# A change to a kernel

A Trainium2 kernel in Tile. Each change is traced through the code before it is run; then its result is given, and at the end why.

## The inputs

From the reference program:

~~~python
D_MODEL = 1024
BATCH = 1
SEQ = 256
DEPTH = 1
POOL_WINDOWS = (2, 4, 8, 16)
POOL_GROUPS = 4
POOL_GC = 64
POOL_W = POOL_GROUPS * POOL_GC
M_HEADS = 4
M_DH = 64
M_W = M_HEADS * M_DH
M_CONV = 4
M_CHUNK = 128
A_HEADS = 8
A_DH = 64
A_W = A_HEADS * A_DH
MOBA_BLOCK = 256
MOBA_TOPK = 3
Q_BLOCK = 128
MIX_W = POOL_W + M_W + A_W
OFF_MQK = POOL_W
OFF_MV = OFF_MQK + 2 * M_W
OFF_MO = OFF_MV + M_W
OFF_MI = OFF_MO + M_W
OFF_MF = OFF_MI + M_HEADS
OFF_A = OFF_MF + M_HEADS
IN_W = OFF_A + 3 * A_W
D_FF = 2816
FFN_CONV = 3
EPS = 1e-6
kernel_name = 'hybrid_pool_mlstm_moba_convffn'
_drawn_inputs = setup_inputs
def setup_inputs(seed: int = 0) -> dict:
    key = jax.random.key(seed)
    ks = jax.random.split(key, 18)
    nrm = jax.random.normal
    f32 = jnp.float32
    return {
        'x': nrm(ks[0], (BATCH, SEQ, D_MODEL), f32),
        'ln1_g': 1.0 + 0.02 * nrm(ks[1], (DEPTH, D_MODEL), f32),
        'w_in': nrm(ks[2], (DEPTH, D_MODEL, IN_W), f32) * D_MODEL ** -0.5,
        'pool_w': nrm(ks[3], (DEPTH, POOL_GROUPS, POOL_GC, POOL_GC), f32) * POOL_GC ** -0.5,
        'pool_scale': 1.0 + 0.1 * nrm(ks[4], (DEPTH, POOL_W), f32),
        'm_conv': nrm(ks[5], (DEPTH, M_CONV, 2 * M_W), f32) * M_CONV ** -0.5,
        'm_b_i': 0.1 * nrm(ks[6], (DEPTH, M_HEADS), f32),
        'm_b_f': jnp.linspace(3.0, 6.0, M_HEADS, dtype=f32)[None, :] + 0.01 * nrm(ks[7], (DEPTH, M_HEADS), f32),
        'm_norm_g': 1.0 + 0.02 * nrm(ks[8], (DEPTH, M_W), f32),
        'a_q_g': 1.0 + 0.02 * nrm(ks[9], (DEPTH, A_DH), f32),
        'a_k_g': 1.0 + 0.02 * nrm(ks[10], (DEPTH, A_DH), f32),
        'w_out': nrm(ks[11], (DEPTH, MIX_W, D_MODEL), f32) * MIX_W ** -0.5,
        'ln2_g': 1.0 + 0.02 * nrm(ks[12], (DEPTH, D_MODEL), f32),
        'w_up': nrm(ks[13], (DEPTH, D_MODEL, 2 * D_FF), f32) * D_MODEL ** -0.5,
        'ffn_conv': nrm(ks[14], (DEPTH, FFN_CONV, 2 * D_FF), f32) * FFN_CONV ** -0.5,
        'w_down': nrm(ks[15], (DEPTH, D_FF, D_MODEL), f32) * D_FF ** -0.5,
    }
def setup_inputs(seed=0):
    import zlib
    import numpy as np
    out = dict(_drawn_inputs(seed))
    spreads = {}
    factors = {'ln1_g': 3.854,
     'm_b_i': 195.212,
     'm_norm_g': 29.081,
     'a_q_g': 8.0,
     'a_k_g': 8.0,
     'ln2_g': 4.284}
    for name, (base, spread) in spreads.items():
        noise = np.random.default_rng([zlib.crc32(name.encode()), seed]).standard_normal(out[name].shape)
        drawn = base * np.exp(spread * noise) if base else spread * noise
        out[name] = __import__('jax').numpy.asarray(drawn.astype(out[name].dtype))
    for name, factor in factors.items():
        out[name] = (out[name] * factor).astype(out[name].dtype)
    return out
~~~

## The kernel

This version passes the check below. Parts that the changes do not touch are left out, as marked.

~~~python
from contextlib import ExitStack
import numpy as np
import concourse.bass as bass
import concourse.tile as tile
from concourse import mybir
from concourse._compat import with_exitstack
F32 = mybir.dt.float32
F32R = mybir.dt.float32r
BF16 = mybir.dt.bfloat16
AF = mybir.ActivationFunctionType
ALU = mybir.AluOpType
AX = mybir.AxisListType
P = 128
S = 256
D = 1024
KT = D // P
NT = S // P
# ... lines 18 to 21 left out
WIN = (2, 4, 8, 16)
# ... lines 23 to 35 left out
PLACE = {
# ... lines 37 to 41 left out
    7): 3.064854, ("sa", 1): 3.1, ("of", 0, 5): 3.25, ("of", 1, 5): 3.3, ("hi", 1, 0): 3.4, ("of", 0, 6): 3.45,
    ("lo", 1, 0): 3.5, ("hi", 1, 1): 3.55, ("lo", 1, 1): 3.6, ("of", 1, 6): 3.65, ("of", 0, 7): 3.7, ("of", 1,
    7): 3.75, ("sa", 2): 3.8, ("sa", 3): 3.85, ("hi", 1, 2): 3.9, ("lo", 1, 2): 3.92, ("h", 3): 3.934091, ("l",
    3): 3.95, ("hi", 1, 3): 4.667, "n1s": 5.06357, "sum": 5.16357, "setup": 5.29657, ("hi", 2, 0): 5.465431,
    "ld": 5.510634, ("lo", 1, 3): 5.56357, "n1g": 6.375886, "n1n": 6.376586, ("lo", 2, 0): 6.442435, ("hi", 2,
    1): 6.443135, ("of", 1): 6.502359, ("vi", 0): 6.667, ("lo", 2, 1): 6.702359, ("hi", 3, 0): 7.751561, ("vi",
    1): 7.8, ("lo", 3, 0): 9.2, ("of", 0): 9.4, "pg": 9.6, "ga": 9.8, "gain": 10.2, "gm": 10.4, "rbt":
    10.465689, "rb": 10.466389, "gs": 10.6, "bm": 10.8, ("hi", 3, 1): 11.2, ("lo", 3, 1): 11.4, ("hi", 4, 0):
    12.6, "br": 12.641628, ("hi", 5, 0): 12.657334, "gc": 12.8, ("hi", 4, 1): 12.891099, ("hi", 5, 1):
    12.891799, ("cz", "mq", 0): 13.25, ("lo", 4, 0): 13.5, ("cz", "mq", 1): 13.667496, "gco": 13.75, ("lo", 5,
    0): 14.5, ("cy", "mq", 0): 16.22563, ("hi", 6, 1): 16.431567, ("cy", "mq", 1): 16.681567, ("hi", 6, 0):
    16.900324, "gce": 17.336131, ("lo", 4, 1): 17.536131, ("ct", "mq", 0): 18.923608, ("lo", 6, 1): 19.123608,
    ("ct", "mq", 1): 19.333, ("lo", 5, 1): 19.356876, ("hi", 7, 0): 19.573608, ("cz", "mk", 0): 19.756439,
    ("hi", 7, 1): 19.974283, ("lo", 6, 0): 20.129047, ("cz", "mk", 1): 20.129747, ("cy", "mk", 0): 20.210096,
# ... lines 56 to 85 stand in the diff
    "B", 0): 42.929, ("ex", "B", 0): 43.2, ("pt", "A", 1, 1): 43.4, ("PT", "A", 1, 0): 43.6, ("av", "B", 1):
    44.066788, ("S", "B", 1): 44.121934, ("lo", 12, 0): 44.333, ("mx", "B", 1): 44.667, ("pt", "A", 1, 0): 45.5,
    ("av", "A", 1): 45.947298, ("O", "A", 0): 46.25, ("O", "A", 1): 46.375, ("hi", 14, 1): 46.625, ("lo", 14,
    1): 46.829552, ("lo", 12, 1): 46.875, ("ex", "B", 1): 48.333, ("dv", "B", 1): 48.667, ("oh", "A", 1):
    49.333, ("dv", "B", 0): 49.867136, ("ol", "A", 1): 50.077, ("da", "B", 1): 50.154, ("PT", "B", 1, 0):
    50.231, ("hi", 14, 0): 50.308, ("lo", 13, 1): 50.385, ("da", "B", 0): 50.462, ("PT", "B", 0, 0): 50.538,
    ("oh", "A", 0): 50.846, ("PT", "B", 0, 1): 50.905698, ("ol", "A", 0): 50.923, ("PT", "B", 1, 1): 50.982698,
    ("pt", "B", 0, 0): 51.1, ("lo", 14, 0): 51.169245, ("pt", "B", 1, 1): 51.2, ("pt", "B", 0, 1): 51.242237,
    ("pt", "B", 1, 0): 51.3, ("hi", 16, 0): 51.4, ("O", "B", 0): 51.6, ("lo", 16, 0): 51.7, ("hi", 15, 0):
    51.868274, ("O", "B", 1): 51.9, ("lo", 15, 0): 52.333, ("oh", "B", 0): 52.667, ("oh", "B", 1): 53.25, ("ol",
    "B", 1): 53.5, ("ol", "B", 0): 53.75, ("hi", 16, 1): 57.06196, ("hi", 15, 1): 58.81196, ("lo", 16, 1):
    59.06196, ("lo", 15, 1): 59.31196, "n2a": 61.227888, "n2t": 61.561888, "n2r": 62.144888, "n2f": 62.5, "n2e":
    62.75, "n2b": 63.05,
}
SPLITS = (4.6, 5.6, 7.6, 9.6, 10.6, 11.6, 12.6, 13.6, 14.6, 16.6)
IN_UNITS = ["of", "vi", "mq", "mk", "A0", "A1", "pool", "B0", "B1", "V0", "V1"]
PAIRS = {"A": ("akA", "aqA"), "B": ("akB", "aqB"), "V": ("avA", "avB")}
OUT_K = [0, 2, 4, 6]
N_IN = len(IN_UNITS)
N_OUT = len(OUT_K)
N_DOWN = D_FF // 256
U_OUT = N_IN
U_UP = U_OUT + N_OUT
# ... lines 109 to 115 stand in the diff
Q_MC = Q_G2 + KT
Q_PS = Q_MC + 16
Q_GQ = Q_PS + 2
Q_GK = Q_GQ + 1
Q_BI = Q_GK + 1
Q_BF = Q_BI + 1
Q_FC = Q_BF + 1
Q_END = Q_FC + 3 * 2 * NPAIR
@with_exitstack
def kernel_body(
    ctx: ExitStack,
    tc: tile.TileContext,
# ... lines 128 to 134 left out
):
    nc = tc.nc
    cpool = ctx.enter_context(tc.tile_pool(name="cpool", bufs=1))
    wpool = ctx.enter_context(tc.tile_pool(name="wpool", bufs=3))
    first_half = ExitStack()
    tpool = first_half.enter_context(tc.tile_pool(name="tpool", bufs=2))
    dpool = ctx.enter_context(tc.tile_pool(name="dpool", bufs=1, space=bass.MemoryType.DRAM))
    psum = ctx.enter_context(tc.tile_pool(name="psum", bufs=4, space=bass.MemoryType.PSUM))
    mix = ExitStack()
    psum_m = mix.enter_context(tc.tile_pool(name="psum_m", bufs=4, space=bass.MemoryType.PSUM))
    mpool = first_half.enter_context(tc.tile_pool(name="mpool", bufs=1))
    ctx.enter_context(tc.manual_schedule())
# ... lines 147 to 153 stand in the diff
        return psum.tile(shape, F32, tag="aux", name=name, bufs=4)
    hi_t, lo_t, raw_t, home = {}, {}, {}, {}
    more_raw = []
    def unit_cols(u):
        return UMAX if u < N_IN and IN_UNITS[u] in ("vi", "of") else 2048
    s_far, s_raw = {}, {}
    later = [(U_DOWN + i, x) for i in range(N_DOWN) for x in range(1 + (i in SEVEN))]
    def load(u, at=None):
        x = 0
        if u >= U_DOWN:
            if not later:
                return
            u, x = later.pop(0)
        n = 2048 if x else 3 * 512 if u - U_DOWN in SEVEN else unit_cols(u)
        raw = at
        if at is None:
            raw = wpool.tile([P, UMAX], F32, tag="raw", name=f"{('raw', 'sum')[x]}{u}", bufs=RAW_BUFS)
        home[u, x] = at
# ... lines 172 to 180 left out
    def split_hi(u, part, parts):
        if u not in hi_t:
            hi_t[u] = wpool.tile([P, SLOT], F32R, tag="hi", name=f"hi{u}", bufs=HL_BUFS)
        n = unit_cols(u)
        s = slice(part * n // parts, (part + 1) * n // parts)
        nc.scalar.activation(hi_t[u][:, s], raw_t[u][:, s], AF.Copy)
    def split_lo(u, part, parts):
        if u not in lo_t:
            lo_t[u] = wpool.tile([P, SLOT], F32R, tag="lo", name=f"lo{u}", bufs=HL_BUFS)
        n = unit_cols(u)
        s = slice(part * n // parts, (part + 1) * n // parts)
# ... lines 192 to 200 left out
    ones = mpool.tile([P, P], F32, name="ones")
    par = cpool.tile([P, Q_END], F32, name="par")
    con = mpool.tile([P, C_END], F32, name="con")
    nc.gpsimd.memset(ones, 1.0)
    nc.gpsimd.affine_select(ident, ones, [[-1, P]], ALU.is_equal, 0.0, base=0, channel_multiplier=1)
    head = [wpool.tile([P, UMAX], F32, tag="raw", name=f"head{q}", bufs=RAW_BUFS) for q in range(2)]
# ... lines 207 to 211 left out
        return blocks[k // 4][:, k % 4, S:]
    raw_t[1] = wpool.tile([P, UMAX], F32, tag="raw", name="raw1", bufs=RAW_BUFS)
    def first_load(p):
        a, b = PARTS[p]
        c = slice(KT * (a > 0) + HB * a, KT + HB * b)
        d = slice(KT * (0 < a < 4) + HB * (a % 4), KT * (a < 4) + HB * (a % 4 + b - a))
        nc.sync.dma_start(head[a // 4][:, d], xt[:, c])
    for p in range(len(PARTS)):
        first_load(p)
    for a in (0, 4):
        c = slice(a * UMAX // KT, (a + 4) * UMAX // KT)
        nc.sync.dma_start(raw_t[1][:, c], wg[:, c])
# ... lines 224 to 230 stand in the diff
    def table(name):
        nc.scalar.preload_act_table_set(name)
    def hi_lo(hi, lo, src):
        nc.scalar.activation(hi, src, AF.Copy)
        nc.vector.tensor_sub(lo, src, hi.bitcast(F32))
    def rsqrt(v, shape, tag):
        r = tpool.tile(shape, F32, tag=f"{tag}r0", name=f"{tag}r0")
        t = tpool.tile(shape, F32, tag=f"{tag}nt", name=f"{tag}nt")
        nc.scalar.activation(t, v, AF.Ln)
        nc.scalar.activation(r, t, AF.Exp, scale=-0.5)
        nc.vector.scalar_tensor_tensor(t, r, -0.5, r, op0=ALU.mult, op1=ALU.mult)
        nc.vector.tensor_mul(t, t, v)
# ... lines 243 to 247 left out
    def norm_square(t, c, parts, tag):
        if c == 0:
            sst[t] = tpool.tile([P, parts], F32, tag=f"ss{parts}", name=f"{tag}ss{t}")
# ... lines 251 to 253 left out
    def norm_sum(t, tag):
        ss = sst[t]
        v = tpool.tile([P, 1], F32, tag="ssv", name=f"{tag}v{t}")
# ... lines 257 to 260 left out
    def norm_apply(t, tag):
        r = rsqrt(sst[t], [P, 1], "row")
        xn = big(f"{tag}xn{t}")
        for c in range(2):
            s = slice(c * 512, c * 512 + 512)
# ... lines 266 to 272 left out
    def norm_transpose(t, tag):
        if t:
            up_t["r", t] = aux([P, 512], f"upr{t}")
        pts = [aux([P, 3, P], f"{tag}pt{t}_{b}") for b in range(3)]
# ... lines 277 to 279 left out
    def norm_evict(t, pts, g, ks=range(KT)):
        for k in [NORM_ORDER[i] for i in ks]:
            dh = h_hi[:, k, t * P:(t + 1) * P]
            dl = h_lo[:, k, t * P:(t + 1) * P]
            pt = pts[k // 3][:, k % 3, :]
            nc.scalar.activation(dh, pt, AF.Copy, scale=g[:, k:k + 1])
            nc.vector.scalar_tensor_tensor(dl, pt, g[:, k:k + 1], dh.bitcast(F32), op0=ALU.mult, op1=ALU.subtract)
# ... lines 287 to 296 left out
    def product_rows(u, dst, t, ks=range(KT)):
        hw, lw = operand(hi_t, u), operand(lo_t, u)
        ts_ = slice(t * P, (t + 1) * P)
        for two in zip(ks[::2], ks[1::2]):
            for k in two:
                nc.tensor.matmul(dst, h_hi[:, k, ts_], hw[:, k, :], start=k == 0, stop=False)
                nc.tensor.matmul(dst, h_lo[:, k, ts_], hw[:, k, :], start=False, stop=False)
            for k in two:
# ... lines 305 to 313 left out
    h_fb = wpool.tile([P, SLOT], F32, tag="hi", name="h_f", bufs=HL_BUFS)
    h_f = h_fb[:, :KT * S].rearrange("p (k c) -> p k c", c=S)
    sq1 = wpool.tile([P, SLOT], F32, tag="lo", name="sq1", bufs=HL_BUFS)[:, :KT * S]
    sqk = sq1.rearrange("p (k c) -> p k c", c=S)
    rb = mpool.tile([P, S], F32, name="rb")
# ... lines 319 to 321 left out
    def first_hi(q):
        ks = slice(*QUARTERS[q])
        nc.scalar.activation(h_hi[:, ks, :], h_f[:, ks, :], AF.Copy)
    def first_lo(q):
        ks = slice(*QUARTERS[q])
# ... lines 327 to 332 left out
    n1v = tpool.tile([P, NT], F32, tag="n1v", name="n1v")
    def first_square(q):
        ks = slice(*QUARTERS[q])
# ... lines 336 to 346 left out
    def first_factors():
        r = newton("n1")
        for t in range(NT):
            r_t[t] = r[:, t:t + 1]
            diag = mid(f"diag{t}", P)
# ... lines 352 to 358 left out
    def factors():
        nc.scalar.activation(rb, r_t["b"], AF.Copy)
    pieces = {}
    def put(key, f, *after, at=None):
        place = PLACE.get(key, at)
        if place is None:
            place = max(pieces[a][0] for a in after) + STEP
        for a in after:
            assert pieces[a][0] < place, (key, a)
        pieces[key] = (place, f, after)
    mix_hi = mpool.tile([P, KT, S], F32R, name="mix_hi")
    mix_lo = mpool.tile([P, KT, S], F32R, name="mix_lo")
    mask = mpool.tile([P, S], F32, name="mask")
    mb = mpool.tile([P, 3, 4, P], F32, name="mb")
    gg = mpool.tile([P, 1], F32, name="gg")
    v_aug = mpool.tile([P, NT, 4, 65], F32, name="v_aug")
    gates = mpool.tile([P, NT, 8], F32, name="gates")
    gm = mpool.tile([P, NT, 256], F32, name="gm")
    rows = mpool.tile([4, 2, S], F32, name="rows")
    cols = mpool.tile([P, NT, 8], F32, name="cols")
    av = mpool.tile([P, NT, 512], F32, name="av")
    ps_t, sb = {}, {}
# ... lines 381 to 388 left out
    def setup_gain():
        nc.vector.scalar_tensor_tensor(gg, pcol(Q_GQ), 0.125, pcol(Q_GK), op0=ALU.mult, op1=ALU.mult)
# ... lines 391 to 395 left out
    def bulk_pair(name, t, half):
# ... lines 397 to 402 left out
        dst, ts_ = ps_t[name[0], t], slice(t * P, (t + 1) * P)
# ... lines 404 to 418 left out
            nc.tensor.matmul(ps_t["of", t], h_f[:, k, t * P:(t + 1) * P], wk(k), start=k == 0, stop=k == KT - 1)
    def evict_of(t):
        ps = ps_t["of", t]
        nc.scalar.activation(gates[:, t, 4:8], ps[:, 256:260], AF.Copy, scale=r_t[t])
        nc.scalar.activation(gm[:, t, :], ps[:, :256], AF.Copy, scale=r_t[t])
    def evict_vi(t):
        ps = ps_t["vi", t]
        nc.scalar.activation(gates[:, t, 0:4], ps[:, 256:260], AF.Copy, scale=r_t[t])
        nc.scalar.activation(v_aug[:, t, :, :64], ps[:, :256].rearrange("p (h e) -> p h e", e=64), AF.Copy,
                             scale=r_t[t])
    def conv_z(name, j):
        z = tpool.tile([P, S], F32, tag="cz", name=f"{name}z{j}")
        nc.vector.tensor_mul(z, ps_t[name, j], rb)
        sb["z", name, j] = z
    def conv_y(name, j):
        y = mpool.tile([P, S], F32, name=f"{name}T{j}")
        nc.scalar.activation(y, sb["z", name, j], AF.Copy, scale=pcol(Q_MC + (0 if name == "mq" else 2) + j + 12))
        sb[name, j] = y
# ... lines 437 to 444 left out
    def sigmoids():
# ... lines 446 to 448 left out
        for key in QK:
            sb["sg", key] = mid("sg")
# ... lines 451 to 456 left out
    def guess(key, v, shape, tag):
        r = tpool.tile(shape, F32, tag=f"{tag}r0", name=f"{tag}r0")
        t = tpool.tile(shape, F32, tag=f"{tag}nt", name=f"{tag}nt")
        nc.scalar.activation(t, v, AF.Ln)
        nc.scalar.activation(r, t, AF.Exp, scale=-0.5)
# ... lines 462 to 468 left out
    def head_squares(name, t):
        sq = mid(f"{name}sq{t}")
        nc.scalar.activation(sq, ps_t[name, t], AF.Square, scale=r_t[t])
        sb["sq", name, t] = sq
    def head_sums(name, t):
        if t == 0:
            sb["ss", name] = tpool.tile([P, NT, 4], F32, tag=name[:2] + "ss", name=f"{name}ss")
# ... lines 476 to 482 left out
    def evict_q(name, t):
        q = mid(f"{name}{t}")
        nc.scalar.activation(q, ps_t[name, t], AF.Copy, scale=r_t[t])
# ... lines 486 to 493 left out
    def evict_k(g, t):
        k = mid(f"kn{g}{t}")
# ... lines 496 to 499 left out
    def qk_t(name):
        pt = aux([P, 2, S], f"{name}T")
        for j in range(2):
            for t in range(NT):
                nc.tensor.transpose(pt[:, j, t * P:(t + 1) * P], sb["row", name, t][:, j * P:(j + 1) * P], ident)
        ps_t["T", name] = pt
    def qk_out(name, j):
        y = mpool.tile([P, S], F32, name=f"{name}T{j}")
        nc.scalar.activation(y, ps_t["T", name][:, j, :], AF.Copy, scale=gg if name[1] == "k" else 1.0)
        sb[name, j] = y
    def evict_av(name, t):
        c = 256 * (name == "avB")
        nc.scalar.activation(av[:, t, c:c + 256], ps_t[name, t], AF.Copy, scale=r_t[t])
# ... lines 513 to 520 left out
    def gate_logs():
        fa = mid("fa")[:4, :]
        nc.scalar.activation(fa, ps_t["pg"][:, 1, :], AF.Abs, bias=b_f)
        nc.scalar.activation(fa, fa, AF.Exp, scale=-1.0)
        nc.scalar.activation(fa, fa, AF.Ln, bias=1.0)
        sb["fa"] = fa
    def gate_min():
        sb["mn"] = mid("mn")[:4, :]
        nc.vector.tensor_scalar(sb["mn"], ps_t["pg"][:, 1, :], b_f, 0.0, op0=ALU.add, op1=ALU.min)
    def gate_scans():
        mr = mid("mr", 384)[:4, :]
        nc.vector.tensor_tensor_scan(gc, sb["mn"], sb["fa"], 0.0, op0=ALU.add, op1=ALU.subtract)
        nc.vector.scalar_tensor_tensor(ar, ps_t["pg"][:, 0, :], b_i, gc, op0=ALU.add, op1=ALU.subtract)
        nc.vector.tensor_tensor_scan(mr[:, P:], ar, ar, 0.0, op0=ALU.max, op1=ALU.max)
        nc.vector.tensor_copy(mr[:, :P], mr[:, S:])
        nc.vector.tensor_add(gc, gc, mr[:, P:])
        sb["mr"] = mr
    def spread_max():
        sb["far"] = dpool.tile([3, 4, P], F32, name="far")
        nc.sync.dma_start(sb["far"].rearrange("b h c -> h b c"), sb["mr"].rearrange("h (b c) -> h b c", c=P))
# ... lines 541 to 551 left out
    def gate_cols_exp():
        nc.scalar.activation(cols[:, :, 4:8], ps_t["mcols"][:, :, 4:8], AF.Exp, scale=-1.0)
    def decay(h):
        e = mb[:, :, h, :]
        nc.scalar.activation(e[:, 1:], e[:, 1:], AF.Exp, bias=cols[:, 0, h:h + 1], scale=-1.0)
        nc.scalar.activation(e[:, 0], e[:, 0], AF.Exp, bias=cols[:, 1, h:h + 1], scale=-1.0)
        sb["wt", h] = e
    def mscore_t(j):
        for half in range(2):
            ps_t["mS", 2 * j + half] = aux([P, 3, P], f"mS{2 * j + half}")
        q, k = sb["mq", j], sb["mk", j]
        for s, o in ((0, slice(1, 3)), (1, 0)):
            for half in range(2):
                hs = slice(64 * half, 64 * half + 64)
                nc.tensor.matmul(ps_t["mS", 2 * j + half][:, o], k[hs, s * P:(s + 1) * P], q[hs, s * P:],
                                 start=True, stop=True)
    def mscore(h):
        e = sb["wt", h]
        nc.vector.scalar_tensor_tensor(e, ps_t["mS", h], 0.125, e, op0=ALU.mult, op1=ALU.mult)
    def mnum_t(t):
        pn = aux([P, 4, 65], f"num{t}")
        for h in range(4):
            e = sb["wt", h]
# ... lines 575 to 580 left out
    def mnum(t):
        pn = ps_t["num", t]
        num, den = pn[:, :, :64], pn[:, :, 64]
        rho = tpool.tile([P, 4], F32, tag="rho", name=f"rho{t}")
# ... lines 585 to 587 left out
        hm = mid(f"hm{t}").rearrange("p (h e) -> p h e", e=64)
        nc.vector.tensor_tensor(hm, num, rho.unsqueeze(2).to_broadcast([P, 4, 64]), op=ALU.mult)
        sb["hm", t] = hm
    def mnum_squares(t):
        sq = mid(f"hsq{t}").rearrange("p (h e) -> p h e", e=64)
        nc.scalar.activation(sq, sb["hm", t], AF.Square)
        sb["hsq", t] = sq
    def mnum_sums(t):
        v = tpool.tile([P, 4], F32, tag="hv", name=f"hv{t}")
# ... lines 597 to 599 left out
    def mnum_guess(t):
        guess(("hm", t), sb["hv", t], [P, 4], "hm")
    def mnorm(t):
        hm, r = sb["hm", t], newton(("hm", t))
        nc.vector.tensor_tensor(hm, hm, r.unsqueeze(2).to_broadcast([P, 4, 64]), op=ALU.mult)
        hf = hm.rearrange("p h e -> p (h e)")
        nc.vector.tensor_mul(hf, hf, gm[:, t, :])
        sb["hf", t] = hf
    def mout_t(t):
        pt = aux([P, 2, P], f"hmT{t}")
        for j in range(2):
            nc.tensor.transpose(pt[:, j, :], sb["hf", t][:, j * P:(j + 1) * P], ident)
        ps_t["hmT", t] = pt
    def out_hi(dst, key):
        nc.scalar.activation(mix_hi[dst], ps_t[key], AF.Copy)
    def out_lo(dst, key):
        nc.vector.tensor_sub(mix_lo[dst], ps_t[key], mix_hi[dst].bitcast(F32))
    spans = ((0, slice(0, P)), (1, slice(P, 384)))
    def score_t(g, j):
        q, k = sb["aq" + g, j], sb["ak" + g, j]
        pss = [aux([P, 384], f"S{g}{j}{half}") for half in range(2)]
        for o, t in ((slice(0, P), slice(0, P)), (slice(P, 384), slice(P, S))):
            for half in range(2):
                hs = slice(64 * half, 64 * half + 64)
                nc.tensor.matmul(pss[half][:, o], q[hs, t], k[hs, :t.stop], start=True, stop=True)
        ps_t["S", g, j] = pss
    def prob_max(g, j):
        pss, rq = ps_t["S", g, j], sb["rq", g]
        mx = tpool.tile([P, 2, NT], F32, tag="mx", name=f"mx{g}{j}")
        pr = big(f"pr{g}{j}")[:, :768].rearrange("p (h c) -> p h c", c=384)
        sb["pr", g, j] = pr
        for half in range(2):
            for t, s in spans:
                nc.vector.tensor_tensor_reduce(pr[:, half, s], pss[half][:, s], mask[:, P - P * t:], 1.0, 3 * NEG,
                                               op0=ALU.add, op1=ALU.max, accum_out=mx[:, half, t:t + 1])
        for half in range(2):
            nc.vector.scalar_tensor_tensor(mx[:, half, :], mx[:, half, :], -1.0, rq[:, :, 2 * j + half],
                                           op0=ALU.mult, op1=ALU.mult)
        sb["mx", g, j] = mx
    def prob_exp(g, j):
        pr, rq, mx = sb["pr", g, j], sb["rq", g], sb["mx", g, j]
        sm = tpool.tile([P, 2, NT], F32, tag="sm", name=f"sm{g}{j}")
        for half in range(2):
            for t, s in spans:
                nc.scalar.activation(pr[:, half, s], pr[:, half, s], AF.Exp, bias=mx[:, half, t:t + 1],
                                     scale=rq[:, t, 2 * j + half:2 * j + half + 1],
# ... lines 646 to 652 left out
    def prob_div_act(g, j):
        pr, sm = sb["pr", g, j]
        for t, s in spans:
            nc.scalar.activation(pr[:, 0, s], pr[:, 0, s], AF.Copy, scale=sm[:, 0, t:t + 1])
    def probs_t(g, j, half):
        pr = sb["pr", g, j][0]
        pt = aux([P, 384], f"PT{g}{j}{half}")
        for c in range(0, 384, P):
            nc.tensor.transpose(pt[:, c:c + P], pr[:, half, c:c + P], ident)
        ps_t["PT", g, j, half] = pt
    def probs_sb(g, j, half):
        p = mid(f"pts{g}{j}{half}", 384)
        if half:
            nc.vector.tensor_copy(p, ps_t["PT", g, j, half])
        else:
            nc.scalar.activation(p, ps_t["PT", g, j, half], AF.Copy)
        sb["PT", g, j, half] = p
    def attn_t(g, j):
        tix = 2 * (g == "B") + j
        po = aux([P, S], f"O{g}{j}")
        for s in range(2):
            for half in range(2):
                hd = slice((2 * tix + half) * 64, (2 * tix + half) * 64 + 64)
                o, pts = po[64 * half:64 * half + 64, :], sb["PT", g, j, half]
                if s == 0:
                    nc.tensor.matmul(o, av[:, 0, hd], pts[:, :S], start=True, stop=False)
                else:
# ... lines 680 to 701 stand in the diff
        nc.tensor.matmul(py, con[:, C_PW + j * P:C_PW + (j + 1) * P], sb["pld", j], start=True, stop=True)
        ps_t["ply", j] = py
    def pool_hi(j):
        nc.scalar.activation(mix_hi[:, j, :], ps_t["ply", j], AF.Copy, scale=pcol(Q_PS + j))
    def pool_lo(j):
        nc.vector.scalar_tensor_tensor(mix_lo[:, j, :], ps_t["ply", j], pcol(Q_PS + j),
                                       mix_hi[:, j, :].bitcast(F32), op0=ALU.mult, op1=ALU.subtract)
    acc = {}
    def rows_product(u, lhs, kk, first, last, t, cs=(0, 1), ks=(0, 1), sub=(0, 512)):
        hw = hi_t[u][:, :2048].rearrange("p (k c) -> p k c", c=D)
        lw = lo_t[u][:, :2048].rearrange("p (k c) -> p k c", c=D)
        tok = slice(t * P, (t + 1) * P)
# ... lines 714 to 725 left out
    def residual(t, c):
        s = slice(c * 512, c * 512 + 512)
        nc.vector.tensor_add(xs[:, t, s], acc[t, c], xs[:, t, s])
    def do(f, *a):
        return lambda: f(*a)
    NP = len(PARTS)
    for p in range(NP):
        put(("f", p), do(first_full, p), at=2 * p - 11)
        for t in range(NT):
            put(("of", t, p), do(of_rows, t, p), ("f", p), *([("of", t, p - 1)] if p else []),
                *([("of", 0, p)] if t else [("of", 1, p - 1)] if p else []), at=2 * p - 9.5 + 0.2 * t)
    for q in range(4):
        f = [("f", p) for p in range(*QUARTERS[q])]
        put(("h", q), do(first_hi, q), *f, at=2 * q - 8.5)
        put(("l", q), do(first_lo, q), ("h", q), at=2 * q - 8)
    for q in range(4):
        put(("hi", 1, q), do(split_hi, 1, q, 4), at=(-0.5, 0, 4.4, 4.5)[q])
        put(("lo", 1, q), do(split_lo, 1, q, 4), ("hi", 1, q), at=(0.5, 1, 4.45, 4.55)[q])
    for q in range(4):
        put(("sq", q), do(first_square, q), at=2 * q - 8.45)
    put("ld", next_loads, ("of", 1, NP - 1), *((n, q) for n in ("h", "l", "sq") for q in range(4)), at=0.5)
    for n in range(4):
        put(("sa", n), do(first_add, n),
            *((("sq", 2 * n), ("sq", 2 * n + 1)) if n < 2 else (("sa", 0), ("sa", 1)) if n == 2 else (("sa", 2),)),
            at=(-5.5, -1.2, -1, 3.94)[n])
    put("n1s", first_sums_t, ("sa", 3), at=4.55)
    put("sum", first_mean, "n1s", at=4.65)
    n = 4
    done, part = {}, {}
    for name in IN_UNITS[1:]:
        two = name[0] in PAIRS
        f = bulk_pair if two else bulk_rows if name == "vi" else bulk_cols
        order = [(0, 0), (0, 1), (1, 0), (1, 1)]
        for j, half in sorted(order, key=lambda o: o[::-1]) if two or name == "vi" else order:
            put(("b", n), do(f, name, j, half), at=n)
            for m in PAIRS[name[0]] if two else (name,):
# ... lines 762 to 765 left out
    for i, t in OUT_ORDER:
        for k in range(2):
            put(("b", n), do(w_out, i, t, k), at=n)
            done["wo", i, t] = ("b", n)
            n += 1
    for c in range(2):
        for i in (2, 3):
            for k in range(2):
                put(("b", n), do(w_out, i, 1, k, (c,)), at=n)
# ... lines 775 to 777 left out
    for u in range(2, U_UP + 2):
        for q in range(2):
            at = SPLITS[h] if h < len(SPLITS) else SPLITS[-1] + 2 * (h - len(SPLITS) + 1)
            put(("hi", u, q), do(split_hi, u, q, 2), at=at)
            put(("lo", u, q), do(split_lo, u, q, 2), ("hi", u, q), at=at + 1)
            h += 1
    put("n1g", lambda: guess("n1", n1v, [P, NT], "n1"), "sum", at=4.7)
    put("n1n", do(first_factors), "n1g", at=4.8)
# ... lines 786 to 788 left out
        put(("of", t), do(evict_of, t), "n1n", ("of", t, NP - 1))
        put(("vi", t), do(evict_vi, t), "n1n", done["vi", t])
    put("setup", setup, at=8.2)
    put("gain", setup_gain, at=8.2)
    put("pg", gates_t, ("of", 0), ("of", 1), ("vi", 0), ("vi", 1))
    put("ga", gate_logs, "pg")
    put("gm", gate_min, "pg")
    put("gs", gate_scans, "ga", "gm")
    put("bm", spread_max, "gs")
    put("br", spread_back, "bm", "setup")
    put("gc", gate_cols_t, "gs")
    put("gco", gate_cols, "gc")
# ... lines 801 to 807 stand in the diff
        for j in range(2):
            put(("cz", name, j), do(conv_z, name, j), "rb", done[name, j])
            put(("cy", name, j), do(conv_y, name, j), ("cz", name, j))
            put(("ct", name, j), do(conv_taps, name, j), ("cy", name, j))
    put("sig", sigmoids, ("of", 0), ("of", 1), *(("ct", *k) for k in QK))
    for k in QK:
        put(("si", k), do(silu, k), "sig")
    for t in range(NT):
        put(("gg", t), do(gate_gain, t), "sig")
    for h in range(4):
        put(("wt", h), do(decay, h), "br", "gco")
    for j in range(2):
        put(("mS", j), do(mscore_t, j), ("si", ("mq", j)), ("si", ("mk", j)))
        for h in (2 * j, 2 * j + 1):
            put(("me", h), do(mscore, h), ("mS", j), ("wt", h))
    for t in range(NT):
        put(("mN", t), do(mnum_t, t), *(("me", h) for h in range(4)), ("vi", 0), ("vi", 1), "setup")
        put(("md", t), do(mnum, t), ("mN", t), "gce")
        put(("mq2", t), do(mnum_squares, t), ("md", t))
        put(("mr", t), do(mnum_sums, t), ("mq2", t))
        put(("ml", t), do(mnum_guess, t), ("mr", t))
        put(("mn", t), do(mnorm, t), ("ml", t), ("gg", t))
        put(("mT", t), do(mout_t, t), ("mn", t))
        dst = (slice(None), slice(2, 4), slice(t * P, (t + 1) * P))
        put(("mh", t), do(out_hi, dst, ("hmT", t)), ("mT", t))
        put(("mlo", t), do(out_lo, dst, ("hmT", t)), ("mh", t))
    for g in "AB":
        for name in ("ak" + g, "aq" + g):
            for t in range(NT):
                put(("hq", name, t), do(head_squares, name, t), "n1n", done[name, t])
                put(("hs", name, t), do(head_sums, name, t), ("hq", name, t))
                if name[1] == "q":
                    put(("qe", name, t), do(evict_q, name, t), "n1n", done[name, t])
            put(("hm", name), do(head_mean, name), ("hs", name, 0), ("hs", name, 1))
            put(("hg", name), do(head_guess, name), ("hm", name))
        put(("kn", g), do(k_norm, g), ("hg", "ak" + g))
        for t in range(NT):
            put(("ke", g, t), do(evict_k, g, t), ("kn", g))
        put(("qn", g), do(q_norm, g), ("hg", "aq" + g))
        put(("kT", g), do(qk_t, "ak" + g), ("ke", g, 0), ("ke", g, 1))
        put(("qT", g), do(qk_t, "aq" + g), ("qe", "aq" + g, 0), ("qe", "aq" + g, 1))
        for j in range(2):
            put(("ko", g, j), do(qk_out, "ak" + g, j), ("kT", g), "gain")
            put(("qo", g, j), do(qk_out, "aq" + g, j), ("qT", g))
        for j in range(2):
            put(("S", g, j), do(score_t, g, j), ("ko", g, j), ("qo", g, j), "setup")
            put(("mx", g, j), do(prob_max, g, j), ("S", g, j), ("qn", g))
            put(("ex", g, j), do(prob_exp, g, j), ("mx", g, j))
            put(("dv", g, j), do(prob_div, g, j), ("ex", g, j))
            put(("da", g, j), do(prob_div_act, g, j), ("dv", g, j))
            for half in range(2):
                put(("PT", g, j, half), do(probs_t, g, j, half), ("dv", g, j) if half else ("da", g, j))
                put(("pt", g, j, half), do(probs_sb, g, j, half), ("PT", g, j, half))
# ... lines 861 to 863 left out
    for g in "AB":
        for j in range(2):
            tix = 2 * (g == "B") + j
            dst = (slice(None), 4 + tix, slice(None))
            put(("O", g, j), do(attn_t, g, j), ("pt", g, j, 0), ("pt", g, j, 1), ("av", g, 0), ("av", g, 1))
# ... lines 869 to 878 left out
    made = ((("pll", 0), ("pll", 1)), (("mlo", 0), ("mlo", 1)), (("ol", "A", 0), ("ol", "A", 1)),
            (("ol", "B", 0), ("ol", "B", 1)))
    for n in range(4, n_end):
        if n < 8:
            half = part[n][1]
            need(("b", n), *(("lo", 1, q) for q in range(2 * half, 2 * half + 2)),
                 *(("l", q) for q in range(2 * half + 2)))
        elif n < 44:
            need(("b", n), ("lo", *part[n]))
        elif n < 56:
            i, t = OUT_ORDER[(n - 44) // 2]
            need(("b", n), ("lo", U_OUT + i, n % 2), *(made[i][t:t + 1] if i == 1 else made[i]))
# ... lines 891 to 896 left out
    put("n2a", lambda: [norm2_add(0, 0), norm2_add(0, 1), norm_scale(0, "n2")], done["wo", 3, 0],
        at=n_end - 4 + 0.5)
    put("n2t", do(norm2_transpose, 0), "n2a", at=n_end - 2 + 0.3)
    put("n2e", lambda: norm_evict(0, n2[0], g2), "n2t", at=n_end - 2 + 0.5)
    put("n2r", do(residual, 1, 0), ("b", n_end - 5), "n2a", at=n_end - 2 + 0.4)
    put("n2f", do(split_hi, U_UP + 2, 0, 4), ("hi", U_UP + 1, 1), at=n_end - 1 + 0.4)
    put("n2b", do(norm_square, 1, 0, 2, "n2"), "n2r", "n2e", at=n_end - 1 + 0.5)
# ... lines 904 to 906 left out
    def up_rows(t, ks):
        if t == 0 and ks[0] == 0:
            up_t["r", t] = mm([P, 512], f"upr{t}")
        ts_ = slice(t * P, (t + 1) * P)
# ... lines 911 to 917 left out
    def up_rows_out(t):
        up_r[t] = a_sv[:, 2 * t:2 * t + 2, :].rearrange("p j t -> p (j t)")
        nc.scalar.activation(up_r[t], up_t["r", t], AF.Copy)
# ... lines 921 to 940 left out
    fpool = ctx.enter_context(tc.tile_pool(name="fpool", bufs=1))
# ... lines 942 to 944 left out
    slot = {2 * i + k: 2 * n + k for n, i in enumerate(SEVEN) for k in range(2)}
    upool = ctx.enter_context(tc.tile_pool(name="upool", bufs=1))
    def pair(name):
        return upool.tile([P, 2 * S], F32, tag="pair", name=name, bufs=3)
    def one(name):
        return upool.tile([P, S], F32, tag="one", name=name, bufs=4)
    for n in range(MORE_RAW):
        more_raw.append(upool.tile([P, 2048], F32, name=f"more_raw{n}"))
# ... lines 953 to 963 left out
    psum_u = ctx.enter_context(tc.tile_pool(name="psum_u", bufs=2, space=bass.MemoryType.PSUM))
    def up(i, half):
        u = U_UP + i
        w = operand((hi_t, lo_t)[half], u)
        if half == 0:
            up_t[i] = psum_u.tile([P, 2, 2 * S], F32, tag="up", name=f"up{i}", bufs=2)
# ... lines 970 to 977 left out
    def up_sum(i):
        ps = up_t[i]
        zl = pair(f"zl{i}").rearrange("p (j t) -> p j t", t=S)
        nc.scalar.activation(zl, ps[:, :, S:], AF.Copy)
# ... lines 982 to 984 left out
    def up_last(i):
        for j in range(2):
            n = 10 + 2 * i + j
            y_t[i, j] = one(f"fy{i}{j}") if i > 1 else a_sv[:, n, :]
            nc.scalar.activation(y_t[i, j], up_t[i][j], AF.Copy, scale=pcol(Q_FC + i + NPAIR * j + 4 * NPAIR))
# ... lines 990 to 1002 left out
    def up_out_hi(i):
        n = P if i in slot and i % 2 == 0 else S
        nc.scalar.activation(a_hi[:, i, :n], y_t[i, 1][:, :n], AF.Copy)
# ... lines 1006 to 1010 left out
    def far_step(i, n):
        b = w[U_DOWN + i].rearrange("p (b c) -> p b c", c=512)
        at, src, block = ((slice(0, 1), b, 0), (slice(1, 3), b, 2), (slice(3, 4), b, 1), (slice(0, 2), b, 3),
                          (slice(2, 3), s_far[i], 0), (slice(3, 4), s_far[i], 2))[n]
        nc.gpsimd.dma_start(s_far[i][:, at, :], src[:, block:block + 1, :].to_broadcast([P, at.stop - at.start, 512]),
# ... lines 1016 to 1096 left out
    def down_seven(i):
        if i == SEVEN[0]:
            for a, b in ((1, 5), (6, 7)):
                m = psum_u.tile([P, 2, 2 * S], F32, tag="up", name=f"m{a}{b}", bufs=2)
# ... lines 1101 to 1108 left out
    def half_hl(h, l, src, s):
        nc.scalar.activation(h[:, s], src, AF.Copy)
        nc.vector.tensor_sub(l[:, s], src, h[:, s].bitcast(F32))
    def sums(i):
        u = U_DOWN + i
        raw, s = raw_t[u], s_raw[i]
        hi_t[u], p_hi[i] = (wpool.tile([P, SLOT], F32R, tag="hi", name=f"{n}{u}", bufs=HL_BUFS) for n in ("hi", "ph"))
        lo_t[u], p_lo[i] = (wpool.tile([P, SLOT], F32R, tag="lo", name=f"{n}{u}", bufs=HL_BUFS) for n in ("lo", "pl"))
# ... lines 1117 to 1119 left out
        halves = slice(0, 768), slice(768, 1536)
        if d:
            d[0]()
        nc.scalar.activation(hi_t[u][:, halves[0]], raw[:, halves[0]], AF.Copy)
        nc.vector.tensor_sub(lo_t[u][:, halves[0]], raw[:, halves[0]], hi_t[u][:, halves[0]].bitcast(F32))
        yield
        nc.scalar.activation(hi_t[u][:, halves[1]], raw[:, halves[1]], AF.Copy)
# ... lines 1127 to 1134 left out
        half_hl(p_hi[i], p_lo[i], s[:, :D], slice(0, D))
        hi_lo(*s_hl[i], a_sv[:, 2 * n:2 * n + 2, :].rearrange("p k t -> p (k t)"))
        half_hl(p_hi[i], p_lo[i], s[:, D:2048], slice(D, 2 * D))
        load_next(u, 1)
        yield
    def prepare(i):
        if i in SEVEN:
            for _ in sums(i):
# ... lines 1143 to 1146 left out
    def combine():
        x = [[xs[:, t, c * 512:c * 512 + 512] for c in range(2)] for t in range(NT)]
        m1, v = pair("m1"), pair("mv")
        nc.scalar.activation(m1, m_t[1], AF.Copy)
# ... lines 1151 to 1158 left out
    def finish(t, c, sub=(0, 512), queue=nc.sync):
        s = slice(c * 512 + sub[0], c * 512 + sub[1])
# ... lines 1161 to 1165 left out
    first = sums(SEVEN[0])
# ... lines 1167 to 1177 left out
    for i in range(N_DOWN):
        pairs.append(pairs[-1] + 1 + (i in SEVEN))
    ready = 3
    for i in range(LAST[0]):
        while ready < N_DOWN and pairs[ready + 1] - HL_BUFS <= pairs[i]:
# ... lines 1183 to 1200 left out
    for h, (sub, queue) in enumerate((((0, 256), nc.scalar), ((256, 512), nc.sync))):
        acc[1, 1] = psum_u.tile([P, 2, 2 * S], F32, tag="up", name=f"tail{h}", bufs=2)[:, 0]
# ... lines 1203 to 1205 left out
def _units(w_in, w_out, w_up, w_down):
    off = {"mq": 256, "mk": 512, "aqA": 1288, "aqB": 1544, "akA": 1800, "akB": 2056, "avA": 2312, "avB": 2568,
# ... lines 1208 to 1214 left out
    w = np.zeros((N_UNITS, P, 2048), np.float32)
    for u, n in enumerate(IN_UNITS):
        if n in off:
            w[u] = cols(w_in[:, off[n]:off[n] + 256])
        elif n[0] in PAIRS:
            r = slice(512 * int(n[1]), 512 * int(n[1]) + 512)
            w[u] = quad(np.concatenate([w_in[r, off[m]:off[m] + 256] for m in PAIRS[n[0]]], 1))
    wf = np.concatenate([w_in[:, 1024:1280], w_in[:, 1284:1288]], 1)
    wg = cols(np.concatenate([w_in[:, 768:1024], w_in[:, 1280:1284]], 1))
    for i, kk in enumerate(OUT_K):
        w[U_OUT + i] = rows(w_out[kk * P:(kk + 2) * P])
    up = [np.concatenate([w_up[:, i * P:(i + 1) * P], w_up[:, D_FF + i * P:D_FF + (i + 1) * P]], 1)
          for i in range(NPAIR)]
    for i in range(2):
        w[U_UP + i] = quad(np.concatenate(up[:2], 1)[512 * i:512 * i + 512])
# ... lines 1230 to 1236 left out
def _params(v):
    p = np.zeros((P, Q_END), np.float32)
    p[:, Q_G2:Q_G2 + KT] = v["ln2_g"][0].reshape(KT, P).T
    p[:, Q_MC:Q_MC + 16] = v["m_conv"][0].reshape(16, P).T
    p[:, Q_PS:Q_PS + 2] = v["pool_scale"][0].reshape(2, P).T
    p[:64, Q_GQ] = p[64:, Q_GQ] = v["a_q_g"][0]
    p[:64, Q_GK] = p[64:, Q_GK] = v["a_k_g"][0]
    p[:4, Q_BI] = v["m_b_i"][0]
    p[:4, Q_BF] = v["m_b_f"][0]
    p[:, Q_FC:Q_FC + 6 * NPAIR] = v["ffn_conv"][0].reshape(6 * NPAIR, P).T
    return p
def _xt(v, wf):
    b = np.concatenate([v["x"][0].T.reshape(KT, P, S), wf.reshape(KT, P, HB - S)], 2)
    return np.ascontiguousarray(np.concatenate([v["ln1_g"][0].reshape(KT, P).T,
# ... lines 1251 to 1261 stand in the diff
    return c
def kernel(**inputs):
    import concourse.bacc as _bacc
    import concourse.tile as _tile
    from concourse.bass_utils import run_bass_kernel_spmd as _run
    v = {k: np.asarray(a) for k, a in inputs.items()}
    w, wf, wg = _units(v["w_in"][0], v["w_out"][0], v["w_up"][0], v["w_down"][0])
    arrays = {
        "in_x": v["x"][0], "in_w": w, "in_wg": wg, "in_xt": _xt(v, wf), "in_params": _params(v),
        "in_consts": _consts(v),
    }
    nc = _bacc.Bacc("TRN2", target_bir_lowering=False, num_devices=1)
    args = [nc.dram_tensor(n, a.shape, F32, kind="ExternalInput").ap() for n, a in arrays.items()]
    args.append(nc.dram_tensor("out_y", (S, D), F32, kind="ExternalOutput").ap())
# ... lines 1276 to 1279 left out
~~~

## The check

Each version is built for the chip and then run in the instruction-level simulator with its race detector on. The run must end, and the outputs must be finite and agree with the reference within bounds. A version can fail by a data race, a semaphore race, a deadlock, NaN or inf, wrong values, a read of memory that it has not written, or a refusal by the build. The simulator fills memory that was never written with NaN and refuses most reads of bytes that still belong to an earlier tile. Tile gives a tile its slot at its first write; tiles of one tag take their slots in the order in which the code first writes them, while other ready work may be reordered; a deadlock over slots is found when the kernel is built. The race detector takes semaphore waits and drains, with what follows from them, as order. Queue order serves between TensorE's matmuls and transposes, except in the row-tile case below; on another engine it does not order a compute instruction's write after an earlier compute instruction's read, whatever the distance. It also counts as data races, when nothing orders them, two engines on one PSUM bank and 32-partition quadrant, reads included; two matmuls from different row tiles of one tiling mode into one bank and quadrant; and two Pool instructions in which different Q7 cores both read or both write the same 16 partitions, the cores being counted from each operand's start partition. A wait on an engine's compute instruction covers its earlier compute instructions. Most reads of SBUF or PSUM bytes last written under another tensor's name are refused, padding included.

## Change 1, to the kernel above

~~~diff
--- before.py
+++ after.py
@@ -56,30 +56,30 @@
     ("cy", "mk", 1): 20.553096, ("ct", "mk", 0): 21.286, ("ct", "mk", 1): 21.429, "sig": 21.571, ("hi", 8, 0):
     21.695816, ("lo", 7, 0): 21.696516, ("si", ("mk", 0)): 21.76009, ("si", ("mq", 0)): 21.857, ("hq", "akA",
     0): 22.557677, ("si", ("mk", 1)): 22.558377, ("si", ("mq", 1)): 22.649106, ("lo", 7, 1): 22.667, ("gg", 1):
-    23.363106, "bs": 23.429, ("wt", 3): 23.571, ("wt", 2): 23.714, ("gg", 0): 24.714, ("hq", "aqA", 1):
-    24.820418, ("hq", "akA", 1): 24.857, ("plz", 0): 25.071, ("mS", 0): 25.143, ("wt", 0): 25.280511, ("hq",
-    "aqA", 0): 25.281211, ("hs", "akA", 0): 25.319364, ("qe", "aqA", 0): 25.338098, ("mS", 1): 25.357, ("hs",
-    "akA", 1): 25.429, ("hm", "akA"): 25.5, ("hg", "akA"): 25.571, ("qe", "aqA", 1): 25.740981, ("me", 2):
-    25.786, ("me", 0): 25.801288, ("kn", "A"): 25.857, ("ke", "A", 0): 25.929, ("ke", "A", 1): 26.2, ("wt", 1):
-    26.4, ("me", 3): 26.539857, ("me", 1): 26.6, ("hi", 10, 0): 26.8, ("plz", 1): 27.671124, ("kT", "A"):
-    28.077, ("hi", 8, 1): 28.231, ("ko", "A", 0): 28.308, ("hs", "aqA", 0): 28.385, ("qT", "A"): 28.462, ("hs",
-    "aqA", 1): 28.538, ("mN", 0): 28.615, ("qo", "A", 1): 28.692, ("hm", "aqA"): 28.769, ("ko", "A", 1): 28.846,
-    ("md", 0): 28.923, ("hg", "aqA"): 29.1, ("lo", 8, 0): 29.2, ("qo", "A", 0): 29.3, ("S", "A", 0): 29.430955,
-    ("qn", "A"): 29.7, ("mx", "A", 0): 29.8, ("hi", 9, 0): 29.819585, ("hi", 9, 1): 29.837926, ("S", "A", 1):
-    29.850134, ("mx", "A", 1): 29.9, ("lo", 8, 1): 30.125, ("lo", 9, 0): 30.25, ("mN", 1): 30.375, ("ex", "A",
-    0): 30.625, ("md", 1): 30.875, ("ex", "A", 1): 31.5, ("dv", "A", 1): 32.2, ("mq2", 1): 32.4, ("lo", 9, 1):
-    32.877487, ("mq2", 0): 33.333, ("mr", 1): 33.733215, ("mr", 0): 33.975695, ("ml", 1): 34.286, ("hi", 11, 0):
-    34.344179, ("dv", "A", 0): 34.344879, ("lo", 10, 0): 34.429, ("hq", "akB", 0): 34.451695, ("qe", "aqB", 0):
-    34.571, ("hs", "akB", 0): 34.613683, ("mn", 1): 34.714, ("qe", "aqB", 1): 35.222, ("da", "A", 0): 35.333,
-    ("hq", "akB", 1): 35.556, ("hs", "akB", 1): 35.667, ("ml", 0): 35.750007, ("hm", "akB"): 35.778, ("hq",
-    "aqB", 1): 35.889, ("lo", 11, 0): 36.083, ("hq", "aqB", 0): 36.167, ("PT", "A", 0, 1): 36.25, ("qT", "B"):
-    36.333, ("pt", "A", 0, 1): 36.483143, ("ply", 1): 36.5, ("hg", "akB"): 36.542704, ("kn", "B"): 36.543404,
-    ("hs", "aqB", 0): 36.833, ("ke", "B", 0): 36.917, ("hi", 11, 1): 37.167, ("ke", "B", 1): 37.5, ("qo", "B",
-    0): 37.567146, ("hi", 10, 1): 37.567846, ("plh", 1): 37.667, ("pll", 1): 37.833, ("hs", "aqB", 1): 38.333,
-    ("PT", "A", 0, 0): 38.5, ("mT", 1): 38.667, ("mn", 0): 38.785611, ("kT", "B"): 39.111, ("qo", "B", 1):
-    39.222, ("mh", 1): 39.405301, ("hi", 12, 1): 39.464752, ("ko", "B", 0): 39.499666, ("mlo", 1): 39.556,
-    ("lo", 10, 1): 39.667, ("hi", 13, 1): 39.778, ("pt", "A", 0, 0): 40.129899, ("hi", 13, 0): 40.667, ("ply",
-    0): 41.01191, ("hm", "aqB"): 41.167, ("lo", 11, 1): 41.5, ("hg", "aqB"): 41.640284, ("S", "B", 0):
+    23.363106, ("wt", 3): 23.571, ("wt", 2): 23.714, ("gg", 0): 24.714, ("hq", "aqA", 1): 24.820418, ("hq",
+    "akA", 1): 24.857, ("plz", 0): 25.071, ("mS", 0): 25.143, ("wt", 0): 25.280511, ("hq", "aqA", 0): 25.281211,
+    ("hs", "akA", 0): 25.319364, ("qe", "aqA", 0): 25.338098, ("mS", 1): 25.357, ("hs", "akA", 1): 25.429,
+    ("hm", "akA"): 25.5, ("hg", "akA"): 25.571, ("qe", "aqA", 1): 25.740981, ("me", 2): 25.786, ("me", 0):
+    25.801288, ("kn", "A"): 25.857, ("ke", "A", 0): 25.929, ("ke", "A", 1): 26.2, ("wt", 1): 26.4, ("me", 3):
+    26.539857, ("me", 1): 26.6, ("hi", 10, 0): 26.8, ("plz", 1): 27.671124, ("kT", "A"): 28.077, ("hi", 8, 1):
+    28.231, ("ko", "A", 0): 28.308, ("hs", "aqA", 0): 28.385, ("qT", "A"): 28.462, ("hs", "aqA", 1): 28.538,
+    ("mN", 0): 28.615, ("qo", "A", 1): 28.692, ("hm", "aqA"): 28.769, ("ko", "A", 1): 28.846, ("md", 0): 28.923,
+    ("hg", "aqA"): 29.1, ("lo", 8, 0): 29.2, ("qo", "A", 0): 29.3, ("S", "A", 0): 29.430955, ("qn", "A"): 29.7,
+    ("mx", "A", 0): 29.8, ("hi", 9, 0): 29.819585, ("hi", 9, 1): 29.837926, ("S", "A", 1): 29.850134, ("mx",
+    "A", 1): 29.9, ("lo", 8, 1): 30.125, ("lo", 9, 0): 30.25, ("mN", 1): 30.375, ("ex", "A", 0): 30.625, ("md",
+    1): 30.875, ("ex", "A", 1): 31.5, ("dv", "A", 1): 32.2, ("mq2", 1): 32.4, ("lo", 9, 1): 32.877487, ("pla",
+    0): 33., ("mq2", 0): 33.333, ("mr", 1): 33.733215, ("mr", 0): 33.975695, ("pla", 1): 34., ("ml", 1): 34.286,
+    ("hi", 11, 0): 34.344179, ("dv", "A", 0): 34.344879, ("lo", 10, 0): 34.429, ("hq", "akB", 0): 34.451695,
+    ("qe", "aqB", 0): 34.571, ("hs", "akB", 0): 34.613683, ("mn", 1): 34.714, ("qe", "aqB", 1): 35.222, ("da",
+    "A", 0): 35.333, ("hq", "akB", 1): 35.556, ("hs", "akB", 1): 35.667, ("ml", 0): 35.750007, ("hm", "akB"):
+    35.778, ("hq", "aqB", 1): 35.889, ("lo", 11, 0): 36.083, ("hq", "aqB", 0): 36.167, ("PT", "A", 0, 1): 36.25,
+    ("qT", "B"): 36.333, ("pt", "A", 0, 1): 36.483143, ("ply", 1): 36.5, ("hg", "akB"): 36.542704, ("kn", "B"):
+    36.543404, ("hs", "aqB", 0): 36.833, ("ke", "B", 0): 36.917, ("hi", 11, 1): 37.167, ("ke", "B", 1): 37.5,
+    ("qo", "B", 0): 37.567146, ("hi", 10, 1): 37.567846, ("plh", 1): 37.667, ("pll", 1): 37.833, ("hs", "aqB",
+    1): 38.333, ("PT", "A", 0, 0): 38.5, ("mT", 1): 38.667, ("mn", 0): 38.785611, ("kT", "B"): 39.111, ("qo",
+    "B", 1): 39.222, ("mh", 1): 39.405301, ("hi", 12, 1): 39.464752, ("ko", "B", 0): 39.499666, ("mlo", 1):
+    39.556, ("lo", 10, 1): 39.667, ("hi", 13, 1): 39.778, ("pt", "A", 0, 0): 40.129899, ("hi", 13, 0): 40.667,
+    ("ply", 0): 41.01191, ("hm", "aqB"): 41.167, ("lo", 11, 1): 41.5, ("hg", "aqB"): 41.640284, ("S", "B", 0):
     41.676097, ("ko", "B", 1): 41.842097, ("qn", "B"): 42.080097, ("hi", 12, 0): 42.152097, ("av", "A", 0):
     42.214, ("mx", "B", 0): 42.286, ("PT", "A", 1, 1): 42.357, ("da", "A", 1): 42.399139, ("lo", 13, 0): 42.429,
     ("mT", 0): 42.571, ("mh", 0): 42.643, ("mlo", 0): 42.714, ("plh", 0): 42.786, ("pll", 0): 42.857, ("av",
@@ -109,7 +109,8 @@
 U_DOWN = U_UP + NPAIR
 N_UNITS = U_DOWN + N_DOWN
 C_RCNT = 0
-C_MN = C_RCNT + 2 * S
+C_INV = C_RCNT + 2 * 16
+C_MN = C_INV + 2
 C_PW = C_MN + 256
 C_END = C_PW + 2 * P
 Q_G2 = 0
@@ -147,7 +148,7 @@
     def big(name):
         return tpool.tile([P, D], F32, tag="big", name=name, bufs=3)
     def mid(name, n=S):
-        return tpool.tile([P, 384], F32, tag="mid", name=name, bufs=7)[:, :n]
+        return tpool.tile([P, 384], F32, tag="mid", name=name, bufs=4)[:, :n]
     def mm(shape, name):
         return psum_m.tile(shape, F32, tag="mm", name=name, bufs=4)
     def aux(shape, name):
@@ -224,7 +225,6 @@
     load(2)
     nc.sync.dma_start(par, params)
     nc.sync.dma_start(con, consts)
-    rcnt = con[:, :C_MN].rearrange("p (j c) -> p j c", c=S)
     g2 = par[:, Q_G2:Q_G2 + KT]
     def pcol(c):
         return par[:, c:c + 1]
@@ -680,22 +680,28 @@
                     nc.tensor.matmul(o[:, P:], av[:, 1, hd], pts[:, S:], start=False, stop=True)
         ps_t["O", g, j] = po
     def pool_z(j):
-        z = mid(f"plz{j}", 16 + S)
-        nc.gpsimd.memset(z[:, :16], 0.0)
+        z, *two = [mpool.tile([P, 16 + S], F32, name=f"pl{n}{j}") for n in "zab"]
+        for tile_ in (z, *two):
+            nc.gpsimd.memset(tile_[:, :16], 0.0)
         nc.vector.tensor_mul(z[:, 16:], ps_t["pool", j], rb)
-        low, high = WIN[2 * j], WIN[2 * j + 1]
-        cur, width = z, 1
-        while width < high:
-            nxt = mid(f"plz{j}{width}", 16 + S)
-            nc.gpsimd.memset(nxt[:, :16], 0.0)
-            r = slice(0, P) if 2 * width <= low else slice(64, P)
-            nc.gpsimd.tensor_add(nxt[r, 16:], cur[r, 16:], cur[r, 16 - width:16 + S - width])
-            if 2 * width > low:
-                nc.gpsimd.tensor_copy(nxt[:64, 16:], cur[:64, 16:])
-            cur, width = nxt, 2 * width
-        d = mid(f"pld{j}")
-        nc.gpsimd.tensor_mul(d, cur[:, 16:], rcnt[:, j, :])
-        nc.gpsimd.tensor_sub(d, d, z[:, 16:])
+        sums, width = [z], 1
+        for n in range(2 + 2 * j):
+            r = slice(64 * (n == 1 + 2 * j), P)
+            cur = sums[-1]
+            sums.append(two[n % 2])
+            nc.gpsimd.tensor_add(two[n % 2][r, 16:], cur[r, 16:], cur[r, 16 - width:16 + S - width])
+            width *= 2
+        sb["plz", j], sb["pls", j] = z, sums[-2:]
+        for h in range(2):
+            r = slice(64 * h, 64 * h + 64)
+            few = sums[h - 2][r, 16:32]
+            nc.gpsimd.tensor_mul(few, few, con[r, C_RCNT + 16 * j:C_RCNT + 16 * j + 16])
+    def pool_mean(j):
+        d = sb["pls", j][1][:, 16:]
+        for h in range(2):
+            r = slice(64 * h, 64 * h + 64)
+            nc.scalar.activation(d[r, :], sb["pls", j][h][r, 16:], AF.Copy, scale=con[r, C_INV + j:C_INV + j + 1])
+        nc.gpsimd.tensor_sub(d, d, sb["plz", j][:, 16:])
         sb["pld", j] = d
     def pool_t(j):
         py = aux([P, S], f"ply{j}")
@@ -801,7 +807,8 @@
     put("gce", gate_cols_exp, "gc")
     for j in range(2):
         put(("plz", j), do(pool_z, j), "rb", "setup", done["pool", j])
-        put(("ply", j), do(pool_t, j), ("plz", j), at=(27.9, 23.9)[j])
+        put(("pla", j), do(pool_mean, j), ("plz", j))
+        put(("ply", j), do(pool_t, j), ("pla", j), at=(27.9, 23.9)[j])
         put(("plh", j), do(pool_hi, j), ("ply", j))
         put(("pll", j), do(pool_lo, j), ("plh", j))
     for name in ("mq", "mk"):
@@ -1251,11 +1258,12 @@
                                                 b.transpose(1, 0, 2).reshape(P, KT * HB)], 1))
 def _consts(v):
     c = np.zeros((P, C_END), np.float32)
-    t = np.arange(S) + 1.0
+    t = np.arange(16) + 1.0
     for g in range(4):
-        b = C_RCNT + S * (g // 2)
+        b = C_RCNT + 16 * (g // 2)
         r = slice(64 * (g % 2), 64 * (g % 2) + 64)
-        c[r, b:b + S] = 1.0 / np.minimum(t, WIN[g])
+        c[r, b:b + 16] = WIN[g] / np.minimum(t, WIN[g])
+        c[r, C_INV + g // 2] = 1.0 / WIN[g]
         b = C_PW + P * (g // 2) + 64 * (g % 2)
         c[r, b:b + 64] = v["pool_w"][0, g]
     c[:, C_MN:C_MN + 256] = v["m_norm_g"][0][None]
~~~

### Trace

1. The hunks in the diff's order.
   - `PLACE` loses "bs", gains ("pla", 0) at 33 and ("pla", 1) at 34, and keeps its other places.
   - The constant block shrinks: `C_RCNT` takes 32 columns, and `C_INV` adds 2.
   - Tag "mid" in `tpool` goes from `bufs=7` to `bufs=4`.
   - The view `rcnt` goes.
   - `pool_z` moves from "mid" tiles to six `mpool` tiles. The new `pool_mean` scales on ScalarE and subtracts on Pool.
   - `put` gains "pla" between "plz" and "ply".
   - `_consts` writes 16 ratios and a reciprocal per group.

2. Constants. The pool divides a windowed sum by min(t, W). The new ratio W/min(t, W) on the first 16 columns, followed by the scale 1/W, gives 1/min(t, W). Past column 16, t exceeds every window, so 1/W alone is right. Group g uses rows 64*(g%2) and columns 16*(g//2), and the reader takes `C_RCNT + 16 * j` with rows by h. These agree.

3. `pool_z`, j=0. n=0 gives r=0:128, so a = z + z shifted by 1, window 2. n=1 gives r=64:128, so b = window 4. `sums[-2:]` is (a, b): rows 0:64 take a, rows 64:128 take b. For j=1, trips n=0..3 write a, b, a, b, and the last covers 64:128 only. That leaves a as window 8 and b as window 16. The values are right.

4. Is b read before it is written? For j=0, rows 0:64 of b past the pad are unwritten after `pool_z`. `pool_mean` writes them from a with `activation(d[r, :], ...)` before the `tensor_sub` over all rows. Pads of all three tiles are set to 0 by `memset`. The closing line is the h=0 activation.

5. Operands in `pool_mean`: SBUF input, SBUF output and a [64, 1] scale, which the Trainium skill allows on ScalarE. The Pool operands are all SBUF. Both inputs of each Pool add, and its output, start on the same partition. Tile makes the cross-engine waits. Nothing fails here.

6. Space. Six tiles of 272*4 = 1088 bytes add 6528. The constants save (512-34)*4 = 1912, and three "mid" slots of 1536 bytes save 4608. Before padding the net is +8 bytes, so growth is small.

7. The "mid" tag, with four slots. Early users: `diag0`, `diag1` (6.376), `fa` (9.8), `mn` (10.4), `mr` (10.6). `mr` is the fifth. The `diag` tiles' reader is presumably "rbt" at 10.465689 (its code is left out), which precedes it. The four `sg` tiles at 21.571 just fit. Two are freed by the `si` pieces at 21.76 and 21.857, before the akA square at 22.557677. This closes.

8. Group A, by place, with each tile's last reader:
   - square akA 0 at 22.558, read by "hs" at 25.319;
   - square aqA 1 at 24.820, read at 28.538;
   - square akA 1 at 24.857, read at 25.429;
   - square aqA 0 at 25.281, read at 28.385. Four are live.
   - 25.319 frees one and `evict_q` 0 at 25.338 takes it, held until "qT" at 28.462.
   - 25.429 frees one and `evict_q` 1 at 25.741 takes it, held until 28.462.

   After 25.741 the four slots hold squares aqA 0 and aqA 1 and the two q tiles. Next comes ("ke", "A", 0) at 25.929 with `k = mid(f"kn{g}{t}")`.

9. Can something free a slot before `evict_k` writes? The q tiles wait for "qT" on TensorE at 28.462. That stands behind "kT" at 28.077, which needs both k tiles, so this path closes a cycle. The squares wait for "hs" aqA at 28.385 and 28.538. The bodies of `head_sums` and `evict_k` are partly left out. `evict_k` evicts a PSUM product, so Pool is excluded: the Trainium skill (PSUM) says GpSimd cannot touch PSUM. If both run on VectorE, the "hs" that frees the slot is queued behind the "ke" that waits for it. The Trainium skill (PSUM) calls that queue strict FIFO. If they are on different engines, this place could open, so the suspicion stands but rests on unseen lines.

10. Does being over the count in place order alone mean failure? In the passing kernel `plz` 1 at 27.671 also asks for an eighth slot. Live then are `pld0`, two squares, two q and two k. There, however, "kT" on TensorE frees two slots without needing the pool's work. An excess is harmful only where the release stands behind the waiter.

11. Group B, where the line of the waiting copy is printed. `hm` 0 (28.923) lives until "mT" 0 at 42.571, and `hm` 1 (30.875) until "mT" 1 at 38.667. The q tiles of 34.571 and 35.222 fill the four slots. The akB 1 square at 35.556 needs "qT" B at 36.333, which another queue can supply. Then squares aqB 1 (35.889) and aqB 0 (36.167) fill the slots again, their "hs" being at 38.333 and 36.833. At 36.483 ("pt", "A", 0, 1) runs `nc.vector.tensor_copy(p, ...)` into a new `mid`, with hm0, hm1 and both squares live. A freeing "hs" on VectorE would be behind that copy.

12. Could "mT" 1 on TensorE rescue it? Its tile is one of four "aux" banks. Those in front are PT A 0 1 (held for the blocked copy), the aqB transpose (until "qo" B 1), `ply1` (until "pll" 1 on VectorE, behind the copy) and PT A 0 0. At best it opens one slot late.

13. The demand after that: the `pts` tile of A 0 1 lives until "O" A 0 at 46.25, `hm0` until 42.571, aqB 1 until 38.333, and `evict_k` B 0 and B 1 (36.917, 37.5) until "kT" at 39.111. With `hm1` until 38.667 that is six tiles around 37.5 for four slots. "kT" B needs both k tiles, and "hs" aqB 1 follows "ke" B 1 in place order. The excess recurs with no clear release.

14. Weighing. The pool arithmetic, the constants, initialisation and Pool access close. The four-slot "mid" tag does not: at 25.929, and again from 36.483 to 37.5, a write waits for slots whose readers come later on the same queue or behind its own result. The build is expected to find a slot deadlock. The remaining doubt is the engine of the unseen bodies and how far ready work may be moved ahead.

Verdict before the run: it deadlocks (chance of passing: 14 in 100).

### Result

The version deadlocked.

~~~text
DeadlockException: Deadlock detected!
Tile raw12_771 (needed by I-772, InstDMACopy from kernel.py::179) is waiting for a slot of tag 'raw' of pool 'wpool' (bufs=4); all of that tag's slots are held by raw10_472, raw11_539, raw8_453, raw9_478.
Tile knA0_628 (needed by I-629, InstTensorTensor from kernel.py::496) is waiting for a slot of tag 'mid' of pool 'tpool' (bufs=4); all of that tag's slots are held by aqA0_605, aqA1_619, aqAsq0_601, aqAsq1_566.
If the tiles on a line above must be live at the same time, raise bufs= for their tag or give some of them another tag.
  line 1284, in kernel: with _tile.TileContext(nc) as tc:
~~~

## Why change 1 failed

Another version passed the same check. Against the failing version:

~~~diff
--- before.py
+++ after.py
@@ -148,7 +148,7 @@
     def big(name):
         return tpool.tile([P, D], F32, tag="big", name=name, bufs=3)
     def mid(name, n=S):
-        return tpool.tile([P, 384], F32, tag="mid", name=name, bufs=4)[:, :n]
+        return tpool.tile([P, 384], F32, tag="mid", name=name, bufs=6)[:, :n]
     def mm(shape, name):
         return psum_m.tile(shape, F32, tag="mm", name=name, bufs=4)
     def aux(shape, name):
~~~

The change lowers tag "mid" to `bufs=4`. The message names the four holders when `knA0` asks for a slot: `aqAsq1`, `aqAsq0`, `aqA0`, `aqA1`. They were requested at 24.820418, 25.281211, 25.338098 and 25.740981; `k = mid(f"kn{g}{t}")` for ("ke", "A", 0) comes next, at 25.929.

The releases all come later. The squares are read by "hs" aqA at 28.385 and 28.538. The q rows are read by `qk_t` in "qT" at 28.462, placed after "kT" at 28.077 on TensorE. "kT" depends on both "ke" pieces, so the q rows cannot go before `knA0` is written. I-629, the waiter, is an `InstTensorTensor`. The lines of `head_sums` that read the squares are left out; likely those reductions stand behind it on the same queue.

The `raw12` line is likely a consequence: a load waits for four `raw` slots whose later readers, the weight splits, cannot proceed past the stall.

The repair's `bufs=6` gives `knA0` and `knA1` the fifth and sixth slots, so "kT" and then "qT" can run. That cures the cycle. The earlier kernel had seven slots and also kept the pool tiles in this tag; the change moved those to `mpool` but cut three slots. The rule, that a tile keeps its slot until its readers are done and a slot cycle stops the build, comes from the message and the check.

On a chip. The build stops while the instructions are being ordered, so no program exists and nothing reaches a chip.

The trace in hindsight. The forecast was right. Steps 8 and 9 decided it: they named the exact four holders and the waiter at 25.929. Step 9 left open whether `evict_k` runs on VectorE; the message's `InstTensorTensor` rules out a ScalarE activation for it, though the engine of `head_sums` stays unprinted. Step 9's "evicts a PSUM product" was a guess from left-out lines. Step 7 also rested on unseen code for the `diag` reader.

Step 13's count of six tiles around 37.5 agrees with its own list: `hm0`, `hm1`, the `pts` tile, the aqB 1 square and two k tiles. Six slots hold that list, so the passing run does not test its "no clear release" at four. The message reports only the group A stall, so whether group B would also stall at four slots, as steps 11 to 13 suspect, is not shown.

To carry over. When a change lowers `bufs` of a shared tag, list at each new request the live tiles and their last readers, and check whether any of those readers is queued behind, or depends on, the waiting write; moving some tiles out of the tag does not by itself pay for the slots removed.
